# A change to a kernel

A Trainium2 kernel in Tile. Each change is traced through the code before it is run; then its result is given, and at the end why.

## The inputs

From the reference program:

~~~python
D_MODEL = 1024
BATCH = 1
SEQ = 1024
DEPTH = 2
GRID_W = 64
ROPE_THETA = 10000.0
EPS = 1e-6
NEG_INF = -1e30
Q_BLOCK = 128
MLA_HEADS = 4
MLA_Q_RANK = 192
MLA_KV_RANK = 128
MLA_NOPE_DIM = 64
MLA_ROPE_DIM = 32
MLA_V_DIM = 64
DIFF_HEADS = 4
DIFF_QK_DIM = 32
DIFF_V_DIM = 64
SWA_Q_HEADS = 4
SWA_KV_HEADS = 2
SWA_GROUP = SWA_Q_HEADS // SWA_KV_HEADS
SWA_HEAD_DIM = 64
WINDOW = 128
SWA_BLOCK = 128
NA_HEADS = 4
NA_HEAD_DIM = 64
NA_ROWS_MAX = 8
NA_COLS = 16
D_FF = 4 * D_MODEL
A_OUT = MLA_HEADS * MLA_V_DIM
B_OUT = DIFF_HEADS * DIFF_V_DIM
C_OUT = SWA_Q_HEADS * SWA_HEAD_DIM
D_OUT = NA_HEADS * NA_HEAD_DIM
MIX_WIDTH = A_OUT + B_OUT + C_OUT + D_OUT
IN_COLS = sum(IN_SPLIT_WIDTHS)
kernel_name = 'hybrid_parallel_head_group_encoder'
_drawn_inputs = setup_inputs
def setup_inputs(seed: int = 0) -> dict:
    key = jax.random.key(seed)
    ks = jax.random.split(key, 24)
    f32 = jnp.float32
    L = DEPTH
    def nrm(k, shape, scale):
        return jax.random.normal(k, shape, f32) * scale
    def gain(k, shape):
        return 1.0 + 0.05 * jax.random.normal(k, shape, f32)
    return {
        'x': nrm(ks[0], (BATCH, SEQ, D_MODEL), 1.0),
        'norm1_g': gain(ks[1], (L, D_MODEL)),
        'w_in': nrm(ks[2], (L, D_MODEL, IN_COLS), D_MODEL ** -0.5),
        'mla_q_norm_g': gain(ks[3], (L, MLA_Q_RANK)),
        'mla_w_uq': nrm(ks[4], (L, MLA_Q_RANK, MLA_HEADS * (MLA_NOPE_DIM + MLA_ROPE_DIM)), MLA_Q_RANK ** -0.5),
        'mla_kv_norm_g': gain(ks[5], (L, MLA_KV_RANK)),
        'mla_w_uk': nrm(ks[6], (L, MLA_KV_RANK, MLA_HEADS * MLA_NOPE_DIM), MLA_KV_RANK ** -0.5),
        'mla_w_uv': nrm(ks[7], (L, MLA_KV_RANK, MLA_HEADS * MLA_V_DIM), MLA_KV_RANK ** -0.5),
        'diff_lambda_q1': nrm(ks[8], (L, DIFF_QK_DIM), 0.1),
        'diff_lambda_k1': nrm(ks[9], (L, DIFF_QK_DIM), 0.1),
        'diff_lambda_q2': nrm(ks[10], (L, DIFF_QK_DIM), 0.1),
        'diff_lambda_k2': nrm(ks[11], (L, DIFF_QK_DIM), 0.1),
        'diff_subln_g': gain(ks[12], (L, DIFF_V_DIM)),
        'swa_sinks': nrm(ks[13], (L, SWA_Q_HEADS), 0.5),
        'na_rpb': nrm(ks[14], (L, NA_HEADS, 2 * NA_ROWS_MAX - 1, 2 * NA_COLS - 1), 0.1),
        'out_g_mla': gain(ks[15], (L, A_OUT)),
        'out_g_swa': gain(ks[16], (L, C_OUT)),
        'out_g_na': gain(ks[17], (L, D_OUT)),
        'w_out': nrm(ks[18], (L, MIX_WIDTH, D_MODEL), MIX_WIDTH ** -0.5),
        'norm2_g': gain(ks[19], (L, D_MODEL)),
        'w_up': nrm(ks[20], (L, D_MODEL, D_FF), D_MODEL ** -0.5),
        'w_down': nrm(ks[21], (L, D_FF, D_MODEL), D_FF ** -0.5),
        'final_norm_g': gain(ks[22], (D_MODEL,)),
    }
def setup_inputs(seed=0):
    import zlib
    import numpy as np
    out = dict(_drawn_inputs(seed))
    spreads = {}
    factors = {'mla_q_norm_g': 3.214,
     'diff_lambda_q1': 3.061,
     'diff_lambda_k1': 3.862,
     'diff_subln_g': 3.44,
     'swa_sinks': 8.0,
     'out_g_mla': 3.482,
     'out_g_swa': 3.324,
     'out_g_na': 3.584}
    for name, (base, spread) in spreads.items():
        noise = np.random.default_rng([zlib.crc32(name.encode()), seed]).standard_normal(out[name].shape)
        drawn = base * np.exp(spread * noise) if base else spread * noise
        out[name] = __import__('jax').numpy.asarray(drawn.astype(out[name].dtype))
    for name, factor in factors.items():
        out[name] = (out[name] * factor).astype(out[name].dtype)
    return out
~~~

## The kernel

This version passes the check below. Parts that the changes do not touch are left out, as marked.

~~~python
import math
from contextlib import ExitStack, contextmanager
from collections import deque
from itertools import chain
import numpy as np
import concourse.bass as bass
import concourse.tile as tile
from concourse import mybir
F = mybir.dt.float32
R = mybir.dt.float32r
I32 = mybir.dt.int32
AF = mybir.ActivationFunctionType
ALU = mybir.AluOpType
AX = mybir.AxisListType.X
P = 128
S = 1024
DM = 1024
EPS = 1e-6
NEG = -1e30
LAYERS = 2
T_CQ, T_CQR, T_CKV = 0, 1, 2
T_BQ, T_BK, T_BV = (3, 6), (4, 7), (5, 8)
T_DQ, T_DK, T_DV = (9, 12), (10, 13), (11, 14)
T_CQ2, T_CK, T_CV = (15, 16), 17, 18
def input_tiles():
    run = np.arange(P)
    def rope(c0, g, f):
        return c0 + np.arange(P).reshape(g, 2, f).transpose(1, 0, 2).ravel()
    cqr = np.full(P, -1)
    cqr[0:64] = np.arange(128, 192)
    cqr[64:80] = np.arange(320, 336)
    cqr[96:112] = np.arange(336, 352)
    b = [t for i in range(2) for t in (rope(352 + i * P, 4, 16), rope(608 + i * P, 4, 16), run + 864 + i * P)]
    d = [run + c + i * P for i in range(2) for c in (1632, 1888, 2144)]
    c = [rope(1120, 2, 32), rope(1248, 2, 32), rope(1376, 2, 32), run + 1504]
    return [run, cqr, run + 192] + b + d + c
def host_constants():
    t = np.arange(S, dtype=np.float32)
    def tables(dim):
        half = dim // 2
        ex = (np.arange(0, dim, 2, dtype=np.float32) / np.float32(dim)).astype(np.float64)
        inv = (1.0 / (10000.0 ** ex).astype(np.float32).astype(np.float64)).astype(np.float32)
        ang = (t[None, :] * inv[:, None]).astype(np.float64)
        row = np.arange(P) % half
        c, s = np.cos(ang).astype(np.float32)[row], np.sin(ang).astype(np.float32)[row]
        s = np.where(np.arange(P)[:, None] < 64, s, -s)
        return np.ascontiguousarray(c), np.ascontiguousarray(s)
    c32, s32 = tables(32)
    c64, s64 = tables(64)
    q, k = np.arange(P)[:, None], np.arange(P)[None, :]
    swa = np.zeros((P, 3, P), np.float32)
    swa[:, 0][k < q] = NEG
    swa[:, 2][k > q] = NEG
    return {"c32": c32, "s32": s32, "c64": c64, "s64": s64, "swa": swa, "ident": np.eye(P, dtype=np.float32)}
def neighbours():
    a = np.arange(P)
    q, k = a[:, None], a[None, :]
    r, c, rk, ck = q // 8, q % 8, k // 8, k % 8
    start = np.clip(r - 4, 0, 8)
    row_ok = (rk >= start) & (rk <= start + 7)
    out = np.full((P, 6, P), -1)
    for slot, ok in enumerate((row_ok & (ck >= c), row_ok, row_ok & (ck < c), row_ok, row_ok, row_ok)):
        at = (rk - r + 7) * 31 + 8 * (slot % 3 - 1) + ck - c + 15
        out[:, slot] = np.where(np.broadcast_to(ok, (P, P)), at, -1)
    return out
def tiles_of(w, k):
    n, rows, cols = w.shape
    return w.reshape(n, rows // (k * P), k, P, cols // P, P).transpose(0, 4, 1, 3, 2, 5)
def layout(i):
    def padded(a, axis):
        z = np.zeros([1 if n == axis else s for n, s in enumerate(a.shape)], a.dtype)
        return np.concatenate([a, z], axis)
    n = LAYERS
    out = host_constants()
    out["x"] = i["x"][0].T.reshape(8, P, S)
    out["w_in"] = tiles_of(padded(i["w_in"], 2)[:, :, np.concatenate(input_tiles())], 4)
    wo = i["w_out"].reshape(n, 8, P, DM)[:, [2, 3, 4, 5, 6, 7, 0, 1]].reshape(n, DM, DM)
    out["w_out"] = tiles_of(wo, 4)
    out["w_up"] = tiles_of(i["w_up"], 4)
# ... lines 80 to 82 left out
    cols += [uq[:, :, 2 * t:2 * t + 2, 0:64].reshape(n, 192, P) for t in range(2)]
    q = np.concatenate([np.stack(cols, 1), np.zeros((n, 3, 64, P), uq.dtype)], 2).reshape(n, 6, P, P)
    kv = [i[w][:, None, :, t * P:(t + 1) * P] for w in ("mla_w_uk", "mla_w_uv") for t in range(2)]
    w = np.concatenate([q] + kv + [np.zeros((n, 2, P, P), uq.dtype)], 1)
    out["w_lat"] = w.reshape(n, 3, 4, P, P).transpose(0, 1, 3, 2, 4)
    rpb = padded(i["na_rpb"].reshape(n, 4, 465), 2)
    rpb[..., 465] = NEG
    out["bias"] = rpb[..., neighbours()]
    col = lambda a: a.reshape(n, -1, P).transpose(2, 0, 1).reshape(P, -1)
    gq = np.concatenate([i["mla_q_norm_g"], np.zeros((n, 64), np.float32)], 1)
    sub = np.concatenate([i["diff_subln_g"]] * 2, 1)
    lam = np.stack([i["diff_lambda_" + s] for s in ("q1", "q2", "k1", "k2")], 1)
    wide = lambda a: np.broadcast_to(a.reshape(1, -1), (P, a.size))
    out["par"] = np.concatenate(
        [col(i["norm1_g"]), col(i["norm2_g"]), i["final_norm_g"].reshape(8, P).T]
        + [col(i["out_g_" + s]) for s in ("mla", "swa", "na")]
        + [col(i["mla_kv_norm_g"]), col(gq), col(sub), wide(i["swa_sinks"])], 1)
    out["lam"] = wide(lam)
    return {k: np.ascontiguousarray(v) for k, v in out.items()}
class Trunk:
    def __init__(self, ctx, tc, d, out):
        self.ctx, self.tc, self.nc, self.d, self.out = ctx, tc, tc.nc, d, out
        self.ahead, self.tails = 4, deque()
        pool = lambda **k: ctx.enter_context(tc.tile_pool(**k))
        self.const = pool(name="const", bufs=1)
        self.xp = pool(name="xp", bufs=8)
        self.big = pool(name="big", bufs=16)
        self.wp = pool(name="wp", bufs=3)
        self.cp = pool(name="cols", bufs=2)
        self.dram = pool(name="dram", bufs=1, space=bass.MemoryType.DRAM)
    def load(self, out, in_):
        self.nc.sync.dma_start(out, in_)
    def store(self, out, in_):
        self.nc.sync.dma_start(out, in_)
    def keep(self, out, in_):
        self.nc.sync.dma_start(out, in_)
    @contextmanager
    def banks(self, **n):
        self.phase = getattr(self, "phase", 0) + 1
        with self.tc.tile_pool(name=f"ps{self.phase}", bufs=1, space=bass.MemoryType.PSUM,
                               reuse_waits="tile") as self.psum:
            self.nbanks = n
            yield
    def bank(self, tag, shape=(P, 512)):
        return self.psum.tile(list(shape), F, tag=tag, bufs=self.nbanks[tag], name=tag)
    def mm_ps(self):
        return self.bank("mm")
    def big_tile(self, dt, name):
        return self.big.tile([P, S], dt, tag="big", name=name)
    def tt(self, out, a, b, op=ALU.mult, eng=None):
        (eng or self.nc.vector).tensor_tensor(out=out, in0=a, in1=b, op=op)
    def split(self, hi, lo, src, scale=None, eng=None):
        nc = self.nc
        if scale is None:
            nc.scalar.activation(hi, src, AF.Copy)
            self.tt(lo, src, hi.bitcast(F), ALU.subtract, eng)
        else:
            nc.scalar.activation(hi, src, AF.Copy, scale=scale)
            nc.vector.scalar_tensor_tensor(
                out=lo, in0=src, scalar=scale, in1=hi.bitcast(F), op0=ALU.mult, op1=ALU.subtract)
    def weights(self, src, pool=None, bufs=3):
        pool = pool or self.wp
        st = self.wp.tile([P, 4, P], F, tag="ws", bufs=2, name="ws")
        self.load(st, src)
        wh = pool.tile([P, 4, P], R, tag="wh", bufs=bufs, name="wh")
        wl = pool.tile([P, 4, P], R, tag="wl", bufs=bufs, name="wl")
        self.split(wh, wl, st, eng=self.nc.gpsimd)
        return [(wh[:, k], wl[:, k]) for k in range(4)]
    def wtile(self, src, **kw):
        return self.weights(src[0], **kw) + self.weights(src[1], **kw)
    def passes(self, ps, w, x, sl, start, stop):
        mm = self.nc.tensor.matmul
        mm(ps, w[0], x[0][:, sl], start=start, stop=False)
        mm(ps, w[0], x[1][:, sl], start=False, stop=False)
        mm(ps, w[1], x[0][:, sl], start=False, stop=stop)
    def product(self, ps, ws, xs, n, start=True, stop=True):
        last = len(ws) - 1
        for k, (w, x) in enumerate(zip(ws, xs)):
            self.passes(ps, w, x, slice(n * 512, n * 512 + 512), start and k == 0, stop and k == last)
    def several(self, srcs, xs, banks, ahead=None):
        for c in range(2):
            ws = ahead if ahead and c == 0 else [self.weights(s[c]) for s in srcs]
            for k in range(4):
                for w, b in zip(ws, banks):
                    for n in range(2):
                        self.passes(b[n], w[k], xs[4 * c + k], slice(n * 512, n * 512 + 512),
                                    c == 0 and k == 0, c == 1 and k == 3)
    def rsqrt_cols(self, ms):
        nc = self.nc
        n = ms.shape[1]
        r = self.cp.tile([P, n], F, tag="rs_r", name="rs_r")
        t = self.cp.tile([P, n], F, tag="rs_t", name="rs_t")
        nc.vector.tensor_scalar(r.bitcast(I32), ms.bitcast(I32), -0.5, 1597463007.0, ALU.mult, ALU.add)
        for _ in range(3):
            nc.vector.scalar_tensor_tensor(out=t, in0=r, scalar=-0.5, in1=r, op0=ALU.mult, op1=ALU.mult)
            self.tt(t, t, ms)
            nc.vector.scalar_tensor_tensor(out=r, in0=t, scalar=1.5, in1=r, op0=ALU.add, op1=ALU.mult)
        return r
    def rstd_cols(self, sq, count, rhs):
        nc = self.nc
        g = rhs.shape[1]
        ps = self.bank("mm", [P, 8 * g])
        for t in range(8):
            nc.tensor.matmul(ps[:, t * g:(t + 1) * g], sq[:, t * P:(t + 1) * P], rhs, start=True, stop=True)
        ms = self.cp.tile([P, 8 * g], F, tag="ms", name="ms")
        nc.vector.tensor_scalar(ms, ps, 1.0 / count, EPS, ALU.mult, ALU.add)
        return self.rsqrt_cols(ms)
    def rows_of(self, col, grid=False):
        n = col.shape[1]
        ps = self.bank("mm", [n, P])
        self.nc.tensor.transpose(ps, col, self.ident)
        sb = self.cp.tile([n, P], F, tag="rows", name="rows")
        self.nc.vector.tensor_copy(sb, ps)
        dr = self.dram.tile([n, P], F, tag="rows", bufs=4, name="drows")
        if grid:
            flat = dr.rearrange("a b -> (a b)").rearrange("(r b c) -> b r c", r=16, b=8)
            self.store(flat, sb.rearrange("b (r c) -> b r c", r=16))
        else:
            self.store(dr, sb)
        return dr
    def spread(self, dst, rows, j=0, g=1):
        src = rows.rearrange("(t g) p -> g t p", g=g)[j]
        n = dst.shape[0]
        self.load(dst.rearrange("p (t q) -> p t q", t=8), src.partition_broadcast(n))
    def spread_here(self, dst, col):
        for half in range(2):
            ps = self.mm_ps()
            for t in range(4):
                c = half * 4 + t
                self.nc.tensor.matmul(ps[:, t * P:(t + 1) * P], col[:, c:c + 1].broadcast_to([P, P]), self.ident,
                                      start=True, stop=True)
            self.nc.vector.tensor_copy(dst[:, half * 512:half * 512 + 512], ps)
    def setup(self):
        nc, d = self.nc, self.d
        tile = lambda shape, name, dt=F: self.const.tile(shape, dt, name=name)
        width = d["par"].shape[1]
        par = tile([P, width], "par")
        self.load(par, d["par"])
        self.ident = tile([P, P], "ident")
        self.load(self.ident, d["ident"])
        self.ones = tile([P, 2], "ones")
        nc.vector.memset(self.ones, 1.0)
        self.pairs = tile([P, 2], "pairs")
        nc.vector.memset(self.pairs, 0.0)
        nc.vector.memset(self.pairs[0:64, 0:1], 1.0)
        nc.vector.memset(self.pairs[64:128, 1:2], 1.0)
        self.rb = tile([P, S], "rb")
        self.zero = tile([P, 512], "zero", R)
        nc.vector.memset(self.zero.bitcast(F), 0.0)
        at = 0
        def take(*shape):
            nonlocal at
            n = math.prod(shape)
            v = par[:, at:at + n]
            at += n
            return v.rearrange("p (l k) -> p l k", l=shape[0]) if len(shape) > 1 else v
        L = LAYERS
        self.g1, self.g2, self.gfin = take(L, 8), take(L, 8), take(8)
        self.gout = {n: take(L, 2) for n in ("mla", "swa", "na")}
        self.gkv, self.gq, gsub, self.sink = take(L), take(L, 2), take(L), take(L, 4)
        lam = self.big_tile(F, "lam").rearrange("p (l f) -> p l f", l=L)[:, :, 0:256]
        self.load(lam[:, :, 0:128], d["lam"].rearrange("p (l f) -> p l f", l=L))
        self.gsub = tile([P, L], "g_sub")
        self.nlam = tile([P, L], "nlam")
        e = tile([P, L, 2], "lam_e")
        for l in range(L):
            li = 0.8 - 0.6 * math.exp(-0.3 * l)
            nc.vector.tensor_scalar(self.gsub[:, l:l + 1], gsub[:, l:l + 1], 1.0 - li, None, ALU.mult)
            v = lam[:, l, 128:192]
            self.tt(v, lam[:, l, 0:64], lam[:, l, 64:128])
            nc.vector.tensor_reduce(out=e[:, l], in_=v.rearrange("p (j f) -> p j f", j=2), axis=AX, op=ALU.add)
            nc.scalar.activation(e[:, l], e[:, l], AF.Exp)
            nc.vector.tensor_scalar(e[:, l, 0:1], e[:, l, 0:1], li, None, ALU.add)
            self.tt(self.nlam[:, l:l + 1], e[:, l, 1:2], e[:, l, 0:1], ALU.subtract)
    def squares(self, tiles, pool, tag, bufs):
        acc = None
        for x in tiles:
            s = pool.tile([P, S], F, tag=tag, bufs=bufs, name="sq")
            self.nc.scalar.activation(s, x, AF.Square)
            if acc is None:
                acc = s
            else:
                self.tt(acc, acc, s, ALU.add)
        return acc
    def normed(self, g, tile):
        xs = []
        for k in range(8):
            h, l = tile(f"xh{k}"), tile(f"xl{k}")
            self.split(h, l, self.x[k], scale=g[:, k:k + 1])
            xs.append((h, l))
        return xs
    def attention(self, l):
        nc, tc, d = self.nc, self.tc, self.d
        rb = self.rb
        sbuf = lambda name: tc.tile_pool(name=f"{name}{l}", bufs=1, reuse_waits="tile")
        w_in = lambda t: d["w_in"][l, t]
        dr = lambda shape, name: self.dram.tile(shape, F, tag=name, bufs=1, name=name)
        mix = [None] * 8
        qb, kb, vb = dr([2, 2, 2, 4, 16, S], "qb"), dr([2, 2, 2, 4, 16, S], "kb"), dr([4, P, 8, P], "vb")
        qd, kd, vd = dr([2, 2, P, S], "qd"), dr([2, 2, P, S], "kd"), dr([4, P, 8, P], "vd")
        qc, kc, vc = dr([2, 2, 2, 2, 32, S], "qc"), dr([2, 2, 2, 32, S], "kc"), dr([2, P, 8, P], "vc")
        lat, krd = dr([2, 3, P, S], "lat"), dr([2, 2, 16, S], "krd")
        qa = dr([2, 2, P, S], "qan"), dr([2, 2, 4, 16, S], "qar")
        ka, va = dr([2, 2, P, S], "kan"), dr([4, P, 8, P], "va")
        flat = lambda t: t.rearrange("a h g f s -> a (h g f) s")
        def evacs_b(t):
            return [self.ev_rope(tabs, flat(qb[:, t]), 32 ** -0.5), self.ev_rope(tabs, flat(kb[:, t]), None),
                    self.ev_plain(rb, None, self.to_values(vb[2 * t:2 * t + 2]))]
        def one(t, xs, ev):
            ws = self.wtile(w_in(t))
            for n in range(2):
                ps = self.mm_ps()
                self.product(ps, ws, xs, n)
                ev(n, ps)
        def proj_d():
            for t in range(2):
                one(T_DQ[t], xs, self.ev_grid(rb, self.to_parts(qd[:, t], 0.125)))
                yield True
                one(T_DK[t], xs, self.ev_grid(rb, self.to_parts(kd[:, t])))
                yield True
                one(T_DV[t], xs, self.ev_grid(rb, self.to_values(vd[2 * t:2 * t + 2])))
                yield True
        def proj_c():
            tabs = self.table("64", rb)
            for t in range(2):
                one(T_CQ2[t], xs, self.ev_rope(tabs, flat(qc[:, t]), 0.125))
                yield True
            one(T_CK, xs, self.ev_rope(tabs, flat(kc), None))
            yield True
            one(T_CV, xs, self.ev_plain(rb, None, self.to_values(vc)))
            yield True
        rows = []
        y = {"b": [], "d": [], "c": [], "a": []}
        with sbuf("att") as self.ap:
            with self.banks(mm=2, tr=2, sb=3, pv=1):
                with sbuf("proj") as self.pp:
                    first = [w_in(t) for t in (T_BQ[0], T_BK[0], T_BV[0])]
                    saved = d["x"]
                    if l == 0:
                        self.x = []
                        ahead = []
                        for k in range(8):
                            x = self.xp.tile([P, S], F, tag="x", name=f"x{k}")
                            self.load(x, d["x"][k])
                            self.x.append(x)
                            if k < 3:
                                ahead.append(self.weights(first[k][0]))
                    else:
                        saved = self.dram.tile([8, P, S], F, tag="saved", bufs=1, name="saved")
                        for k in range(8):
                            self.keep(saved[k], self.x[k])
                        ahead = None
                    xs = self.normed(self.g1[:, l], lambda n: self.big_tile(R, n))
                    def wave():
                        return [(self.bank(a), self.bank(b)) for a, b in (("sb", "sb"), ("sb", "tr"), ("tr", "pv"))]
                    banks = wave()
                    acc = self.squares(self.x, self.ap, "p", self.NP)
                    self.several(first, xs, banks, ahead)
                    self.spread_here(rb, self.rstd_cols(acc, DM, self.ones[:, 0:1]))
                    tabs = self.table("32", rb)
                    self.eng = nc.vector
                    for t in range(2):
                        for ev, b in zip(evacs_b(t), banks):
                            for n in range(2):
                                ev(n, b[n])
                        if t == 0:
                            banks = wave()
                            self.several([w_in(t) for t in (T_BQ[1], T_BK[1], T_BV[1])], xs, banks)
                        self.eng = nc.gpsimd
                    fill = chain(self.proj_latent(l, one, xs, rb, tabs, lat, krd, rows), proj_d())
                    self.weave(chain.from_iterable(self.attn_b(l, t, qb, kb, vb, y["b"]) for t in range(2)),
                               fill, self.RB, self.LB)
                    fill = chain(proj_c(), self.latent_up(l, lat, rows, qa, ka, va))
                    self.weave(self.attn_d(l, qd, kd, vd, y["d"]), fill, self.RD, self.LD)
                gout = lambda n: self.gout[n][:, l]
                self.tails.append(self.mix_b(mix, y["b"], self.gsub[:, l:l + 1]))
                self.tails.append(self.mix_group(mix, 4, y["d"], gout("na")))
                self.weave(self.attn_c(l, qc, kc, vc, y["c"]))
                self.tails.append(self.mix_group(mix, 2, y["c"], gout("swa")))
                self.weave(self.attn_a(l, qa, ka, krd, va, y["a"]))
                self.tails.append(self.mix_group(mix, 6, y["a"], gout("mla"), nc.vector))
            with self.banks(mm=8), sbuf("wo") as wo:
                held = deque()
                def rest():
                    ps, ws, n, x = held.popleft()
                    self.product(ps, ws, mix[6:], n, start=False)
                    sl = slice(n * 512, n * 512 + 512)
                    self.tt(x[:, sl], ps, x[:, sl], ALU.add)
                for m in range(8):
                    x = self.xp.tile([P, S], F, tag="x", name=f"x{m}")
                    self.load(x, saved[m])
                    self.x[m] = x
                    ws = self.wtile(d["w_out"][l, m], pool=wo, bufs=5)
                    for n in range(2):
                        self.tick()
                        if len(held) == 7:
                            self.drain()
                            rest()
                        ps = self.mm_ps()
                        self.product(ps, ws[:6], mix[:6], n, stop=False)
                        held.append((ps, ws[6:], n, x))
                while held:
                    rest()
    NP, RB, RD, LB, LD = 6, (2, 1), (3, 1), 100, 100
    def weave(self, main, fill=iter(()), ratio=(1, 0), lead=0):
        due = 0
        while True:
            with self.tc.high_priority(offset=lead):
                if next(main, None) is None:
                    break
            self.tick()
            due += ratio[1]
            while due >= ratio[0]:
                due -= ratio[0]
                next(fill, None)
        for _ in fill:
            pass
    def table(self, name, rb):
        out = []
        for n in "cs":
            t = self.pp.tile([P, S], F, tag="tab" + n, bufs=1, name="tab" + n)
            self.load(t, self.d[n + name])
            self.tt(t, t, rb)
            out.append(t)
        return out
    def part(self):
        return self.pp.tile([P, 512], F, tag="part", bufs=3, name="part")
    def both(self):
        return self.pp.tile([P, 2, 512], R, tag="both", bufs=2, name="both")
    def scaled(self, out, ps, scale, by):
        if scale is None:
            self.tt(out, ps, by)
        else:
            self.nc.vector.scalar_tensor_tensor(out=out, in0=ps, scalar=scale, in1=by, op0=ALU.mult, op1=ALU.mult)
    def emit_parts(self, src, dst, rows=slice(0, P), scale=None):
        b = self.both()
        self.split(b[rows, 0], b[rows, 1], src, scale, self.eng)
        for o, rr in dst:
            self.keep(o, b.bitcast(F)[rr])
    def ev_rope(self, tabs, dst, scale):
        def ev(n, ps):
            sl = slice(n * 512, n * 512 + 512)
            c, s = tabs
            t1, t2 = self.part(), self.part()
            self.scaled(t1, ps, scale, c[:, sl])
            self.scaled(t2[0:64], ps[64:128], scale, s[64:128, sl])
            self.scaled(t2[64:128], ps[0:64], scale, s[0:64, sl])
            self.tt(t1, t1, t2, ALU.add, self.eng)
            self.emit_parts(t1, [(dst[:, :, sl].rearrange("a p s -> p a s"), slice(0, P))])
        return ev
    def ev_plain(self, rb, scale, then):
        def ev(n, ps):
            y = self.part()
            self.scaled(y, ps, scale, rb[:, n * 512:n * 512 + 512])
            then(n, y)
        return ev
    def ev_grid(self, rb, then):
        ys = []
        def ev(n, ps):
            if n == 0:
                ys.extend([self.part(), self.part()])
            order = lambda t, i: t.rearrange("p (r b c) -> p b r c", b=8, c=8)[:, 4 * i:4 * i + 4]
            for i, y in enumerate(ys):
                self.tt(y.rearrange("p (b r c) -> p b r c", b=4, r=16)[:, :, n * 8:(n + 1) * 8],
                        order(ps, i), order(rb[:, n * 512:n * 512 + 512], i))
            if n == 1:
                for i, y in enumerate(ys):
                    then(i, y)
        return ev
    def to_parts(self, dst, scale=None):
        def then(n, y):
            sl = slice(n * 512, n * 512 + 512)
            self.emit_parts(y, [(dst[:, :, sl].rearrange("a p s -> p a s"), slice(0, P))], scale=scale)
        return then
    def to_values(self, dst):
        nc = self.nc
        def then(n, y):
            ps = self.mm_ps()
            for k in range(4):
                nc.tensor.transpose(ps[:, k * P:(k + 1) * P], y[:, k * P:(k + 1) * P], self.ident)
            src = ps.rearrange("p (k h d) -> p h k d", k=4, h=2)
            b = self.both()
            v = b.rearrange("p h (k e) -> p h k e", k=4)
            nc.scalar.activation(v[..., 0:64], src, AF.Copy)
            self.tt(v[..., 64:128], src, v.bitcast(F)[..., 0:64], ALU.subtract)
            self.keep(dst[:, :, n * 4:n * 4 + 4].rearrange("h p k e -> p h (k e)"), b.bitcast(F))
        return then
    def latent_parts(self, y, g, rows, n, dst, squares):
        nc = self.nc
        sl = slice(n * 512, n * 512 + 512)
        sq = self.part()
        nc.scalar.activation(sq[:rows], y[:rows], AF.Square)
        ps = self.bank("mm", [P, 4])
# ... lines 476 to 479 left out
        self.emit_parts(y[:rows], [(dst[:, :rows, sl].rearrange("a p s -> p a s"), slice(0, rows))],
                        slice(0, rows), g[:rows])
    def proj_latent(self, l, one, xs, rb, tabs, lat, krd, rows_out):
        nc = self.nc
        squares = [self.col("sq%d" % i, 8) for i in range(3)]
        for i, t, g in ((0, T_CQ, self.gq[:, l, 0:1]), (2, T_CKV, self.gkv[:, l:l + 1])):
            one(t, xs, self.ev_plain(rb, None, lambda n, y: self.latent_parts(y, g, P, n, lat[:, i], squares[i])))
            yield True
        c, s = tabs
        def ev(n, ps):
            sl = slice(n * 512, n * 512 + 512)
            y, t2 = self.part(), self.part()
            self.tt(y[0:64], ps[0:64], rb[0:64, sl])
            self.tt(y[64:112], ps[64:112], c[64:112, sl])
            self.tt(t2[64:80], ps[96:112], s[96:112, sl])
            self.tt(t2[96:112], ps[64:80], s[64:80, sl])
            self.tt(y[64:80], y[64:80], t2[64:80], ALU.add)
            self.tt(y[96:112], y[96:112], t2[96:112], ALU.subtract)
            self.emit_parts(y[64:112], [
                (krd[:, 0, :, sl].rearrange("a p s -> p a s"), slice(64, 80)),
                (krd[:, 1, :, sl].rearrange("a p s -> p a s"), slice(96, 112))], slice(64, 112))
            self.latent_parts(y, self.gq[:, l, 1:2], 64, n, lat[:, 1], squares[1])
        one(T_CQR, xs, ev)
        q, k = squares[0], squares[2]
        self.tt(q, q, squares[1], ALU.add)
        for m, count in ((q, 192), (k, 128)):
            nc.vector.tensor_scalar(m, m, 1.0 / count, EPS, ALU.mult, ALU.add)
            rows_out.append(self.rows_of(self.rsqrt_cols(m)))
        yield True
    def latent_up(self, l, lat, rows, qa, ka, va):
        nc, d = self.nc, self.d
        rq, rkv = self.big_tile(F, "rq"), self.big_tile(F, "rkv")
        self.spread(rq, rows[0])
        self.spread(rkv, rows[1])
        parts = []
        for i, r in ((0, P), (1, 64), (2, P)):
            p = []
            for j in range(2):
                t = self.big_tile(R, "latp")
                self.load(t.bitcast(F)[:r], lat[j, i, :r])
                p.append(t[:r])
            parts.append(tuple(p))
        tabs = self.table("32", rq)
        scale = 96 ** -0.5
        (qn, qr), kn = qa, ka
        low = lambda w: (w[0][:64], w[1][:64])
        def two(ws, xs, ev):
            for n in range(2):
                ps = self.mm_ps()
                self.product(ps, ws, xs, n)
                ev(n, ps)
        w0 = self.weights(d["w_lat"][l, 0])
        two([w0[0], low(w0[1])], parts[0:2],
            self.ev_rope(tabs, qr.rearrange("a h g f s -> a (h g f) s"), scale))
        yield True
        plain = lambda r, s, dst: self.ev_plain(r, s, self.to_parts(dst))
        two([w0[2], low(w0[3])], parts[0:2], plain(rq, scale, qn[:, 0]))
        yield True
        w1 = self.weights(d["w_lat"][l, 1])
        two(w1[2:3], parts[2:3], plain(rkv, None, kn[:, 0]))
        yield True
        w2 = self.weights(d["w_lat"][l, 2])
        for t in range(2):
            two(w2[t:t + 1], parts[2:3], self.ev_plain(rkv, None, self.to_values(va[2 * t:2 * t + 2])))
            yield True
        two([w1[0], low(w1[1])], parts[0:2], plain(rq, scale, qn[:, 1]))
        yield True
        two(w1[3:4], parts[2:3], plain(rkv, None, kn[:, 1]))
        yield True
    def stack(self, dt=R):
        return self.xp.tile([P, S], dt, tag="x", name="stack")
    def col(self, tag, n=1):
        return self.cp.tile([P, n], F, tag=tag, bufs=4, name=tag)
    def pv_out(self, pv, y, j, half, grid=False):
        t = self.ap.tile([P, 512], R, tag="ptl", bufs=3, name="pvt").bitcast(F)[0:64]
        self.nc.scalar.activation(t, pv[64:128], AF.Copy)
        a, b, o = pv[0:64], t, y[j * 64:(j + 1) * 64]
        if grid:
            a, b = (v.rearrange("p (b r c) -> p b r c", b=4, r=16) for v in (a, b))
            o = o.rearrange("p (r b c) -> p b r c", b=8, c=8)[:, 4 * half:4 * half + 4]
        else:
            o = o[:, half * 512:half * 512 + 512]
        self.tt(o, a, b, ALU.add)
    def denominators(self, z, dst, grid=False):
        r = self.col("rz", 8)
        self.nc.vector.reciprocal(r, z)
        rows = self.rows_of(r, grid)
        yield
        self.spread(dst, rows)
        yield
    def times(self, y, rz, eng=None):
        self.tt(y, y, rz, eng=eng or self.nc.gpsimd)
        yield
    def tick(self):
        while self.tails:
            if next(self.tails[0], self) is not self:
                return
            self.tails.popleft()
    def drain(self):
        while self.tails:
            self.tick()
    def rz_tile(self):
        return self.ap.tile([P, S], F, tag="rz", bufs=2, name="rz")
    def ypair(self):
        return self.ap.tile([P, S], F, tag="y", bufs=2, name="y")
    def ptile(self):
        return self.ap.tile([P, S], F, tag="p", bufs=self.NP, name="p")
    def vtile(self, src):
        v = self.ap.tile([P, 8, P], R, tag="v", bufs=2, name="v")
        self.load(v.bitcast(F), src)
        return v
    def transposed(self, w):
        return [self.ap.tile([P, 512], R, tag=n, bufs=3, name=n)[:, :w] for n in ("pth", "ptl")]
    def softmax(self, passes, qt, z):
        nm, p = self.col("nm", 2), self.ptile()
# ... lines 595 to 603 left out
        self.nc.scalar.activation(p, p, AF.Exp, bias=nm[:, 1:2], scale=-1.0, accum_out=z)
# ... lines 605 to 623 left out
        def step(job, j):
            t = self.bank("tr")
            for k in range(2):
                for i, p in enumerate(job[0]):
                    nc.tensor.transpose(t[:, k * 256 + i * P:k * 256 + (i + 1) * P],
                                        p[:, (j * 2 + k) * P:(j * 2 + k + 1) * P], self.ident)
            h, lo = self.transposed(512)
            self.split(h, lo, t)
            ready.append((job, j, h, lo))
            if len(ready) > 1:
                product(*ready.pop(0))
# ... lines 635 to 650 left out
    def attn_b(self, l, t, qb, kb, vb, out):
        nc = self.nc
        pair = {}
        def head(h2):
            if h2 == 0:
                pair["y"], pair["rz"] = self.ypair(), self.rz_tile()
            y, rz = pair["y"], pair["rz"]
            qk = []
            for c in range(2):
                g = h2 * 2 + c
                q, k = self.stack(), self.stack()
                qf, kf = q.bitcast(F), k.bitcast(F)
                for i, (a, b) in enumerate(((0, 0), (0, 1), (1, 0))):
                    self.load(qf[i * 32:(i + 1) * 32], qb[a, t, :, g])
                    self.load(kf[i * 32:(i + 1) * 32], kb[b, t, :, g])
                qk.append([(q[0:96], k[0:96])])
            v = self.vtile(vb[2 * t + h2])
            z = [self.col("z0", 8), self.col("z1", 8)]
            def probs(qt):
                ps = []
                for c in range(2):
                    ps.append(self.softmax(qk[c], qt, z[c][:, qt:qt + 1]))
                c = self.col("cb")
                nc.vector.reciprocal(c, z[1][:, qt:qt + 1])
                nc.vector.tensor_scalar(c, c, z[0][:, qt:qt + 1], self.nlam[:, l:l + 1], ALU.mult, ALU.mult)
                nc.scalar.activation(ps[1], ps[1], AF.Copy, scale=c)
                self.tt(ps[0], ps[0], ps[1], ALU.add, nc.gpsimd)
                return ps[0]
            def done():
                self.tails.append(self.denominators(z[0], rz[h2 * 64:(h2 + 1) * 64]))
            return probs, v, y, h2, done
        yield from self.dense([lambda h2=h2: head(h2) for h2 in range(2)])
        self.tails.append(self.sub_norm(pair["y"], pair["rz"], out))
    def sub_norm(self, y, rz, out):
        nc = self.nc
        self.tt(y, y, rz, eng=nc.gpsimd)
# ... lines 687 to 693 left out
        rb = self.rz_tile()
# ... lines 695 to 697 left out
        self.tt(y, y, rb, eng=nc.gpsimd)
        kept = self.dram.tile([P, S], F, tag="yb", bufs=2, name="yb")
        self.keep(kept, y)
        out.append(kept)
        yield
    def attn_a(self, l, qa, kn, krd, va, ys):
        qn, qr = qa
        out = []
        def head(h):
            t, h2 = divmod(h, 2)
            if h2 == 0:
                out.append((self.ypair(), self.rz_tile()))
            y, rz = out[t]
            tl = []
            for nope, rope in (((qn[0, t], qr[0, :, h])), (kn[0, t], krd[0]),
                               (qn[1, t], qr[1, :, h]), (kn[1, t], krd[1])):
                s = self.stack()
                self.load(s.bitcast(F)[0:64], nope[h2 * 64:(h2 + 1) * 64])
                self.load(s.bitcast(F)[64:96], rope)
                tl.append(s[0:96])
            qh, kh, ql, kl = tl
            passes = [(qh, kh), (qh, kl), (ql, kh)]
            v = self.vtile(va[h])
            z = self.col("za", 8)
            def probs(qt):
                return self.softmax(passes, qt, z[:, qt:qt + 1])
            def done():
                self.tails.append(self.denominators(z, rz[h2 * 64:(h2 + 1) * 64]))
                if h2:
                    self.tails.append(self.times(y, rz, self.nc.vector))
            return probs, v, y, h2, done
        yield from self.dense([lambda h=h: head(h) for h in range(4)])
        ys += [y for y, _ in out]
    def banded(self, qs, qhi, kk, kl, v, y, j, finish, grid=False):
        nc = self.nc
        mm = nc.tensor.matmul
        tiles, pair = {}, {}
        def score(i):
            if i % 2 == 0:
                pair["p"] = self.ptile()
            at = i % 2 * 512
            lo, hi = max(i - 1, 0), min(i + 1, 7)
            ks = slice(lo * P, (hi + 1) * P)
            s0, w = at + (lo - i + 1) * P, (hi - lo + 1) * P
            ps = self.bank("sb")[:, :w]
            mm(ps, qs[:, i * P:(i + 1) * P], kk[:, ks], start=True, stop=False)
            mm(ps, qhi[:, i * P:(i + 1) * P], kl[:, ks], start=False, stop=True)
            tiles[i] = pair["p"][:, at:at + 384]
            finish(ps, pair["p"][:, s0:s0 + w], i)
        def parts(kb):
            t = self.bank("tr")
            i0, i1 = max(kb - 1, 0), min(kb + 1, 7)
            for i in range(i0, i1 + 1):
                nc.tensor.transpose(t[:, (i - i0) * P:(i - i0 + 1) * P],
                                    tiles[i][:, (kb - i + 1) * P:(kb - i + 2) * P], self.ident)
            w = (i1 - i0 + 1) * P
            h, l = self.transposed(w)
            self.split(h, l, t[:, :w])
            return h, l, i0, i1
        def apply(pv, half, kb, part):
            h, l, i0, i1 = part
            q0, q1 = max(i0, half * 4), min(i1, half * 4 + 3) + 1
            src = slice((q0 - i0) * P, (q1 - i0) * P)
            dst = pv[:, (q0 - half * 4) * P:(q1 - half * 4) * P]
            mm(dst, v[:, kb], h[:, src], start=False, stop=False)
            mm(dst, v[:, kb], l[:, src], start=False, stop=kb == 4 + 3 * half)
        for i in range(self.ahead):
            score(i)
        yield True
        pv = self.zeroed()
        held = []
        for kb in range(8):
            if kb + self.ahead < 8:
                score(kb + self.ahead)
            part = parts(kb)
            if kb in (3, 4):
                held.append(part)
            if kb <= 4:
                apply(pv, 0, kb, part)
            else:
                apply(pv, 1, kb, part)
            if kb == 4:
                self.pv_out(pv, y, j, 0, grid)
                pv = self.zeroed()
                for i, p in enumerate(held):
                    apply(pv, 1, 3 + i, p)
            yield True
        self.pv_out(pv, y, j, 1, grid)
    def zeroed(self):
        pv = self.bank("pv")
        self.nc.tensor.matmul(pv, self.zero[:, 0:P], self.zero, start=True, stop=False)
        return pv
    def attn_d(self, l, qd, kd, vd, ys):
        nc = self.nc
        for t in range(2):
            y, rz = self.ypair(), self.rz_tile()
            kl = self.stack()
            self.load(kl.bitcast(F), kd[1, t])
            for h2 in range(2):
                h = 2 * t + h2
                bias = self.ap.tile([P, 6, P], F, tag="bias", bufs=1, name="bias")
                self.load(bias, self.d["bias"][l, h])
                kk, qs = self.stack(), self.stack()
                rows = slice(h2 * 64, (h2 + 1) * 64)
                for i in range(2):
                    self.load(kk.bitcast(F)[i * 64:(i + 1) * 64], kd[0, t, rows])
                    self.load(qs.bitcast(F)[i * 64:(i + 1) * 64], qd[i ^ h2, t, rows])
                v = self.vtile(vd[h])
                z = self.col("z0", 8)
                def finish(ps, p, i):
                    b0 = {0: 4, 7: 3}.get(i, 0)
                    w = ps.shape[1]
                    nm = self.col("nb")
                    nc.vector.tensor_tensor_reduce(
                        out=p, in0=ps, in1=bias[:, b0:b0 + w // P].rearrange("p a b -> p (a b)"),
                        scale=-1.0, scalar=3e38, op0=ALU.add, op1=ALU.min, accum_out=nm)
                    nc.scalar.activation(p, p, AF.Exp, bias=nm, scale=-1.0, accum_out=z[:, i:i + 1])
                yield from self.banded(qs, qs[rows], kk, kl[rows], v, y, h2, finish, True)
                self.tails.append(self.denominators(z, rz[h2 * 64:(h2 + 1) * 64], True))
            self.tails.append(self.times(y, rz))
            ys.append(y)
    def attn_c(self, l, qc, kc, vc, ys):
        nc = self.nc
        mask = self.ap.tile([P, 6, P], F, tag="bias", bufs=1, name="mask")[:, 0:3]
        self.load(mask, self.d["swa"])
        for kv in range(2):
            kk, kl = self.stack(), self.stack()
            for i in range(2):
                self.load(kk.bitcast(F)[i * 64:(i + 1) * 64], kc[0, :, kv])
            self.load(kl.bitcast(F)[0:64], kc[1, :, kv])
            v = self.vtile(vc[kv])
            y, rz = self.big_tile(F, "yc"), self.rz_tile()
            for g in range(2):
                h = kv * 2 + g
                qs = self.stack()
                for i in range(2):
                    self.load(qs.bitcast(F)[i * 64:(i + 1) * 64], qc[i, kv, :, g])
                z, es = self.col("z0", 8), self.col("z1", 8)
                sink = self.sink[:, l, h:h + 1]
                def finish(ps, p, i):
                    w = ps.shape[1]
                    s0 = 1 if i == 0 else 0
                    m, nm = self.col("mx"), self.col("nb")
                    nc.vector.tensor_tensor_reduce(
                        out=p, in0=ps, in1=mask[:, s0:s0 + w // P].rearrange("p a b -> p (a b)"),
                        scale=1.0, scalar=-3e38, op0=ALU.add, op1=ALU.max, accum_out=m)
                    nc.vector.tensor_scalar(nm, m, sink, -1.0, ALU.max, ALU.mult)
                    nc.scalar.activation(p, p, AF.Exp, bias=nm, accum_out=z[:, i:i + 1])
                    nc.scalar.activation(es[:, i:i + 1], sink, AF.Exp, bias=nm)
                yield from self.banded(qs, qs[0:64], kk, kl[0:64], v, y, g, finish)
                self.tt(z, z, es, ALU.add)
                self.tails.append(self.denominators(z, rz[g * 64:(g + 1) * 64]))
            self.tails.append(self.times(y, rz))
            ys.append(y)
    def mixed(self, y, g):
        h, l = self.big_tile(R, "mixh"), self.big_tile(R, "mixl")
        self.split(h, l, y, scale=g)
        return h, l
    def mix_b(self, mix, ys, g):
        for t, y in enumerate(ys):
            yt = self.rz_tile()
            self.load(yt, y)
            yield
            mix[t] = self.mixed(yt, g)
            yield
    def mix_group(self, mix, k0, ys, g, eng=None):
        acc = self.squares(ys, self.ap, "rz", 2)
        yield
        r = self.rstd_cols(acc, 256, self.ones[:, 0:1])
        yield
        r = self.rows_of(r)
        yield
        rb = self.rz_tile()
        self.spread(rb, r)
        yield
        for t, y in enumerate(ys):
            self.tt(y, y, rb, eng=eng or self.nc.gpsimd)
            yield
        for t, y in enumerate(ys):
            mix[k0 + t] = self.mixed(y, g[:, t:t + 1])
            yield
    def mlp(self, l):
        nc, tc, d = self.nc, self.tc, self.d
        rb = self.rb
        with self.banks(mm=8), tc.tile_pool(name=f"mlp{l}", bufs=1, reuse_waits="tile") as mp:
            def evac(h, lo, n, ps):
                sl = slice(n * 512, n * 512 + 512)
                r = mp.tile([P, 512], F, tag="r", bufs=2, name="r")
                nc.vector.scalar_tensor_tensor(out=r, in0=ps, scalar=0.0, in1=rb[:, sl],
                                               op0=ALU.max, op1=ALU.mult)
                a = mp.tile([P, 512], F, tag="a", bufs=2, name="a")
                nc.scalar.activation(a, r, AF.Square)
                nc.scalar.activation(h[:, sl], r, AF.Square)
                self.tt(lo[:, sl], a, h.bitcast(F)[:, sl], ALU.subtract)
            act = lambda: (self.big_tile(R, "ah"), self.big_tile(R, "al"))
            xs = self.normed(self.g2[:, l], lambda n: mp.tile([P, S], R, tag=n, name=n))
            first = [(self.mm_ps(), self.mm_ps()) for _ in range(3)]
            self.several([d["w_up"][l, f] for f in range(3)], xs, first)
            acc = self.squares(self.x, mp, "sq", 3)
            self.spread_here(rb, self.rstd_cols(acc, DM, self.ones[:, 0:1]))
            for g in range(8):
                acts = []
                for f in range(4):
# ... lines 901 to 904 left out
                    for n in range(2):
                        if ws is None:
                            ps = first[f][n]
                        else:
                            ps = self.mm_ps()
                            self.product(ps, ws, xs, n)
                        evac(h, lo, n, ps)
                    acts.append((h, lo))
                for m in range(8):
                    ws = self.weights(d["w_down"][l, m, g])
                    for n in range(2):
                        ps = self.mm_ps()
                        self.product(ps, ws, acts, n)
                        sl = slice(n * 512, n * 512 + 512)
                        self.tt(self.x[m][:, sl], ps, self.x[m][:, sl], ALU.add)
    def finish(self):
        nc = self.nc
        with self.banks(mm=8), self.tc.tile_pool(name="fin", bufs=1, reuse_waits="tile") as fp:
            acc = self.squares(self.x, fp, "sq", 3)
            self.spread_here(self.rb, self.rstd_cols(acc, DM, self.ones[:, 0:1]))
            for k in range(8):
                eng = nc.vector
                eng.scalar_tensor_tensor(out=self.x[k], in0=self.x[k], scalar=self.gfin[:, k:k + 1], in1=self.rb,
                                         op0=ALU.mult, op1=ALU.mult)
                self.store(self.out[k], self.x[k])
    def run(self):
        self.setup()
        for l in range(LAYERS):
            self.attention(l)
            self.mlp(l)
        self.finish()
NAMES = [
# ... lines 937 to 941 left out
def kernel(**inputs):
# ... lines 943 to 947 left out
    for n, a in given.items():
        arrays["in_" + n] = a
        d[n] = nc.dram_tensor("in_" + n, a.shape, F, kind="ExternalInput").ap()
    out = nc.dram_tensor("out", (8, P, S), F, kind="ExternalOutput").ap()
# ... lines 952 to 957 left out
~~~

## The check

Each version is built for the chip and then run in the instruction-level simulator with its race detector on. The run must end, and the outputs must be finite and agree with the reference within bounds. A version can fail by a data race, a semaphore race, a deadlock, NaN or inf, wrong values, a read of memory that it has not written, or a refusal by the build. The simulator fills memory that was never written with NaN and refuses most reads of bytes that still belong to an earlier tile. Tile gives a tile its slot at its first write; tiles of one tag take their slots in the order in which the code first writes them, while other ready work may be reordered; a deadlock over slots is found when the kernel is built.

## Change 1, to the kernel above

~~~diff
--- before.py
+++ after.py
@@ -48,9 +48,9 @@
     c32, s32 = tables(32)
     c64, s64 = tables(64)
     q, k = np.arange(P)[:, None], np.arange(P)[None, :]
-    swa = np.zeros((P, 3, P), np.float32)
-    swa[:, 0][k < q] = NEG
-    swa[:, 2][k > q] = NEG
+    swa = np.zeros((P, 768), np.float32)
+    swa[:, 0:P][k < q] = NEG
+    swa[:, 640:768][k > q] = NEG
     return {"c32": c32, "s32": s32, "c64": c64, "s64": s64, "swa": swa, "ident": np.eye(P, dtype=np.float32)}
 def neighbours():
     a = np.arange(P)
@@ -227,8 +227,10 @@
         nc.vector.memset(self.pairs[0:64, 0:1], 1.0)
         nc.vector.memset(self.pairs[64:128, 1:2], 1.0)
         self.rb = tile([P, S], "rb")
-        self.zero = tile([P, 512], "zero", R)
-        nc.vector.memset(self.zero.bitcast(F), 0.0)
+        swa = tile([P, 768], "swa", R)
+        self.load(swa.bitcast(F), d["swa"])
+        self.zero = swa[:, P:640]
+        self.swa = swa.bitcast(F)
         at = 0
         def take(*shape):
             nonlocal at
@@ -314,7 +316,7 @@
         rows = []
         y = {"b": [], "d": [], "c": [], "a": []}
         with sbuf("att") as self.ap:
-            with self.banks(mm=2, tr=2, sb=3, pv=1):
+            with self.banks(mm=1, tr=2, sb=3, pv=2):
                 with sbuf("proj") as self.pp:
                     first = [w_in(t) for t in (T_BQ[0], T_BK[0], T_BV[0])]
                     saved = d["x"]
@@ -349,18 +351,31 @@
                             banks = wave()
                             self.several([w_in(t) for t in (T_BQ[1], T_BK[1], T_BV[1])], xs, banks)
                         self.eng = nc.gpsimd
-                    fill = chain(self.proj_latent(l, one, xs, rb, tabs, lat, krd, rows), proj_d())
+                    gout = lambda n: self.gout[n][:, l]
+                    fill = chain(self.proj_latent(l, one, xs, rb, tabs, lat, krd, rows), proj_d(), proj_c())
                     self.weave(chain.from_iterable(self.attn_b(l, t, qb, kb, vb, y["b"]) for t in range(2)),
                                fill, self.RB, self.LB)
-                    fill = chain(proj_c(), self.latent_up(l, lat, rows, qa, ka, va))
-                    self.weave(self.attn_d(l, qd, kd, vd, y["d"]), fill, self.RD, self.LD)
-                gout = lambda n: self.gout[n][:, l]
-                self.tails.append(self.mix_b(mix, y["b"], self.gsub[:, l:l + 1]))
-                self.tails.append(self.mix_group(mix, 4, y["d"], gout("na")))
-                self.weave(self.attn_c(l, qc, kc, vc, y["c"]))
-                self.tails.append(self.mix_group(mix, 2, y["c"], gout("swa")))
+                    def group_c():
+                        yield from self.attn_c(l, qc, kc, vc, y["c"])
+                        self.tails.append(self.mix_group(mix, 2, y["c"], gout("swa")))
+                    def group_d():
+                        yield from self.attn_d(l, qd, kd, vd, y["d"])
+                        self.tails.append(self.mix_group(mix, 4, y["d"], gout("na")))
+                    def both():
+                        c, d = group_c(), group_d()
+                        while True:
+                            r = [next(g, None) for g in (d, c)]
+                            if not any(r):
+                                return
+                            self.tick()
+                            yield True
+                    self.tails.append(self.mix_b(mix, y["b"], self.gsub[:, l:l + 1]))
+                    self.ahead = 2
+                    self.weave(both(), self.latent_up(l, lat, rows, qa, ka, va), self.RD, self.LD)
                 self.weave(self.attn_a(l, qa, ka, krd, va, y["a"]))
                 self.tails.append(self.mix_group(mix, 6, y["a"], gout("mla"), nc.vector))
+                while None in mix[:6]:
+                    self.tick()
             with self.banks(mm=8), sbuf("wo") as wo:
                 held = deque()
                 def rest():
@@ -383,7 +398,7 @@
                         held.append((ps, ws[6:], n, x))
                 while held:
                     rest()
-    NP, RB, RD, LB, LD = 6, (2, 1), (3, 1), 100, 100
+    NP, RB, RD, LB, LD = 6, (4, 3), (5, 1), 100, 100
     def weave(self, main, fill=iter(()), ratio=(1, 0), lead=0):
         due = 0
         while True:
@@ -818,15 +833,15 @@
             ys.append(y)
     def attn_c(self, l, qc, kc, vc, ys):
         nc = self.nc
-        mask = self.ap.tile([P, 6, P], F, tag="bias", bufs=1, name="mask")[:, 0:3]
-        self.load(mask, self.d["swa"])
+        mask = bass.AP(self.swa.tensor, self.swa.offset, [list(self.swa.ap[0]), [320, 3], [1, P]])
         for kv in range(2):
             kk, kl = self.stack(), self.stack()
             for i in range(2):
                 self.load(kk.bitcast(F)[i * 64:(i + 1) * 64], kc[0, :, kv])
             self.load(kl.bitcast(F)[0:64], kc[1, :, kv])
-            v = self.vtile(vc[kv])
-            y, rz = self.big_tile(F, "yc"), self.rz_tile()
+            v = self.big_tile(R, "vc").rearrange("p (k e) -> p k e", k=8)
+            self.load(v.bitcast(F), vc[kv])
+            y, rz = self.big_tile(F, "yc"), self.big_tile(F, "rzc")
             for g in range(2):
                 h = kv * 2 + g
                 qs = self.stack()
@@ -839,8 +854,8 @@
                     s0 = 1 if i == 0 else 0
                     m, nm = self.col("mx"), self.col("nb")
                     nc.vector.tensor_tensor_reduce(
-                        out=p, in0=ps, in1=mask[:, s0:s0 + w // P].rearrange("p a b -> p (a b)"),
-                        scale=1.0, scalar=-3e38, op0=ALU.add, op1=ALU.max, accum_out=m)
+                        out=p.rearrange("p (a b) -> p a b", b=P), in0=ps.rearrange("p (a b) -> p a b", b=P),
+                        in1=mask[:, s0:s0 + w // P], scale=1.0, scalar=-3e38, op0=ALU.add, op1=ALU.max, accum_out=m)
                     nc.vector.tensor_scalar(nm, m, sink, -1.0, ALU.max, ALU.mult)
                     nc.scalar.activation(p, p, AF.Exp, bias=nm, accum_out=z[:, i:i + 1])
                     nc.scalar.activation(es[:, i:i + 1], sink, AF.Exp, bias=nm)
~~~

### Trace

1. The hunks, in order.
- `host_constants`: `swa` becomes [128, 768], with NEG triangles in columns 0:128 and 640:768 and zeros between.
- `setup`: the `zero` tile and its memset go. A const tile `swa` (R) is loaded through `bitcast(F)`, and `self.zero = swa[:, P:640]`.
- `banks`: tag `mm` 2→1, `pv` 1→2; `tr` 2 and `sb` 3 stay.
- `attention`: `proj_c` joins the first fill. `attn_d` and `attn_c` run interleaved in `both()`, with `latent_up` as fill and `ahead = 2`. `mix_b` is queued earlier and a tick loop follows `attn_a`. Tags touched include `x`, `big`, `p`, `pv`, `mm`, `rz`, `y`, `z0`, `pth`/`ptl`, `v` and `bias`.
- Constants: `RB` (4,3), `RD` (5,1).
- `attn_c`: `mask` becomes a hand-built AP on `swa`; `v` and `rz` move to tag `big`; the `tensor_tensor_reduce` operands become 3-D.

2. Mask and zeros. The AP has dims `[320, 3], [1, P]`, so its blocks start at columns 0, 320 and 640 and the last ends at 768, the row's end. Block 1 (320:448) holds zeros. Tile 0 takes `s0 = 1`, `w = 256`, blocks 1 and 2; tile 7 takes blocks 0 and 1. `self.zero` is 512 columns, 128:640, all zero, written by the `setup` load before `zeroed` reads it. The step of 320 is an element step along the partition, as the Trainium skill ("SBUF — State Buffer") has it for later dims, and the pattern stays inside the row. The load is F to F, so no cast is involved. The values match the old mask.

3. PSUM. The bank sum is 1+2+3+2 = 8. `wave()` uses sb×3, tr×2, pv×1, all within counts.

4. Can `mm=1` form a cycle? In `one`, `ev(n, ps)` may call `to_values`, which runs `ps = self.mm_ps()`. In `ev_plain` the old `ps` is last read by `self.scaled(y, ps, ...)` before `then(n, y)`, so the bank frees first. In `ev_grid` both `tt` reads come before `then`. In the T_CQR `ev`, every `ps` read precedes `latent_parts` and its `self.bank("mm", [P, 4])`. `rstd_cols`, `rows_of` and `spread_here` each read their bank before the next is taken. One bank only serialises the work here.

5. `pv=2` under `both()`. Each `banded` holds one `pv` at a time, and `pv_out` reads it before the next `zeroed()`. Round r calls d, then c, and each head takes 9 rounds. Round 2: D, then C, take the two banks. Round 6 (kb=4): D reads out its bank and takes a third tile, which reuses D's bank; C does the same. Two tiles live, two banks.

6. Tag `p`, NP=6. `score(i)` takes a tile at even i. With `ahead = 2` the takes are round 1 (tiles 0,1), kb=0 (2,3), kb=2 (4,5) and kb=4 (6,7). At kb=4 `parts(4)` reads tiles 3 to 5, so pairs (2,3), (4,5), (6,7) are live: 3 per stream, 6 together. With `ahead = 2`, 6 is the exact fit.

7. Tags `pth`/`ptl`, bufs 3. D's held kb=3 part is ptl #1, C's held kb=3 part is #2 and D's kb=4 part is #3. D's `pv_out` then takes `tag="ptl", bufs=3, name="pvt"` as #4 while `held` still owes `apply(pv, 1, 3 + i, p)`. Is a slot free?
- #1 and #3 are read again by D's held applies. These write the new `pv` from `zeroed()`.
- #2 is read again by C's held apply at its kb=4.
- All three slots are therefore taken when `pvt` needs one.

8. Can D's held applies run first? They need D's new `pv`, the third tile of the tag. Bank A holds D's old `pv`, whose readers are `activation(t, pv[64:128], AF.Copy)` and the following `tt`. That activation is the first write of `pvt` and needs the ptl slot. Bank B holds C's old `pv`, which frees only after C's `pv_out`. So #1 and #3 stay held until a `pv` bank frees.

9. Can C free a bank or #2? C's old `pv` still needs `apply(pv, 0, 4, part)`, which reads C's kb=4 part, ptl #5. C's `pv_out` then needs its own `pvt`, ptl #6. Tiles of one tag are first written in code order, so #5 and #6 come after #4, and no slot is free for them in any case. #2 is released only by C's held apply on C's new `pv`, the fourth of the tag, behind the third.

10. The cycle: `pvt` #4 waits for a ptl slot. Each of #1, #2, #3 waits on an apply into a new `pv`. Each new `pv` waits for bank A or B. Bank A waits on #4 and bank B on #5 and #6. No reordering of ready work breaks this. Did earlier parts leave a slot? The kb=2 parts are read once and freed, but those slots are the ones #1 to #3 occupy.

11. Check against the old counts. A single stream held kb=3 and kb=4 as two ptl tiles, `pvt` took the third slot, and the lone `pv` bank freed after `pv_out`. The constant 3 was exact for one stream. The second stream's held kb=3 part is a fourth live tile. The point of failure is round 6 of the first heads of layer 0.

12. Tag `x`, bufs 8. `attn_d` holds `kl`, `kk`, `qs` and `attn_c` holds `kk`, `kl`, `qs`, which makes 6; the old `self.x` tiles are last read by `normed` and `squares`. This fits.

13. Tag `big`, 16 slots. The 16 `xs` tiles are last read by `proj_c`, now inside the first weave, whose closing `for _ in fill` finishes it. In `both()` the demand through round 6 is `vc`, `yc`, 4 from `mix_b`, and `rq`, `rkv` plus 6 `latp` from the fill at round 5: 14. `rzc` gets its slot at `spread`, later. At kv=1, round 19, `latent_up` still holds its 8 (it needs 7 steps, 35 rounds). The 8, 4 mix tiles, the first `yc`, the new `vc`, `yc` and `rzc` reach 16, a tight fit that lies after round 6.

14. Tags `rz` and `z0`. `rz = self.rz_tile()` in `attn_d` is first written only in `denominators`, so `mix_b`'s `yt` tiles pass through before it. `z0` has 4 slots for two streams. Does `mix_b` see `y["b"]` filled? The `sub_norm` tails precede it in the deque and `enumerate(ys)` starts at its first tick.

15. SBUF. `swa` adds 3072 − 2048 = 1024 bytes per partition, and `proj` stays open as it did over `attn_d`. The full total cannot be formed, so a refusal for space is possible but not shown. The deciding lines of `dense`, `softmax`, `sub_norm` and `latent_parts` are left out and are not relied on.

16. Weighing. The mask values, `mm`, `p` and `x` close. The ptl and pv cycle of steps 7 to 10 follows from printed lines on every schedule, and slot deadlocks are found at build. A space or operand refusal is only possible, and the `big` pressure comes later. The forecast is a deadlock over `ptl` slots reported when the kernel is built.

Verdict before the run: it deadlocks (chance of passing: 6 in 100).

### Result

The version deadlocked.

~~~text
DeadlockException: Deadlock detected!
Tile v_4499 (needed by I-4500, InstDMACopy from kernel.py::114) is waiting for a slot of tag 'v' (without tag= or offset=, a tile's tag is its name) of pool 'att0' (bufs=2); all of that tag's slots are held by v_3649, v_4096.
Tile pv_3977 (needed by I-3978, InstMatmult from kernel.py::803) is waiting for a slot of tag 'pv' (without tag= or offset=, a tile's tag is its name) of pool 'ps1' (bufs=2); all of that tag's slots are held by pv_3700, pv_3718.
Tile stack_4494 (needed by I-4496, InstDMACopy from kernel.py::114) is waiting for a slot of tag 'x' of pool 'xp' (bufs=8); all of that tag's slots are held by stack_3639, stack_3665, stack_3666, stack_4090, stack_4091, stack_4116, stack_4489, stack_4493.
Tile ws_6839 (needed by I-6840, InstDMACopy from kernel.py::114) is waiting for a slot of tag 'ws' (without tag= or offset=, a tile's tag is its name) of pool 'wp' (bufs=2); all of that tag's slots are held by ws_6778, ws_6784.
Tile bias_4491 (needed by I-4492, InstDMACopy from kernel.py::114) is waiting for a slot of tag 'bias' (without tag= or offset=, a tile's tag is its name) of pool 'att0' (bufs=1); all of that tag's slots are held by bias_4088.
Tile p_4177 (needed by I-4182, InstCustomDveAnt from kernel.py::826) is waiting for a slot of tag 'p' (without tag= or offset=, a tile's tag is its name) of pool 'att0' (bufs=6); all of that tag's slots are held by p_3811, p_3828, p_3957, p_3983, p_4099, p_4121.
Tile pth_3997 (needed by I-3999, InstActivation from kernel.py::137) is waiting for a slot of tag 'pth' (without tag= or offset=, a tile's tag is its name) of pool 'att0' (bufs=3); all of that tag's slots are held by pth_3864, pth_3883, pth_3968.
Tile tr_4037 (needed by I-4038, InstMatmult from kernel.py::766) is waiting for a slot of tag 'tr' (without tag= or offset=, a tile's tag is its name) of pool 'ps1' (bufs=2); all of that tag's slots are held by tr_3993, tr_4018.
[cut]
~~~

## Why change 1 failed

Another version passed the same check. Against the failing version (the hunks that bear on the fault; 5 others are left out):

~~~diff
--- before.py
+++ after.py
@@ -316,7 +316,7 @@
         rows = []
         y = {"b": [], "d": [], "c": [], "a": []}
         with sbuf("att") as self.ap:
-            with self.banks(mm=1, tr=2, sb=3, pv=2):
+            with self.banks(mm=2, tr=2, sb=3, pv=1):
                 with sbuf("proj") as self.pp:
                     first = [w_in(t) for t in (T_BQ[0], T_BK[0], T_BV[0])]
                     saved = d["x"]
@@ -340,42 +340,33 @@
                     banks = wave()
                     acc = self.squares(self.x, self.ap, "p", self.NP)
                     self.several(first, xs, banks, ahead)
-                    self.spread_here(rb, self.rstd_cols(acc, DM, self.ones[:, 0:1]))
+                    with tc.high_priority(offset=200):
+                        self.spread_here(rb, self.rstd_cols(acc, DM, self.ones[:, 0:1]))
                     tabs = self.table("32", rb)
                     self.eng = nc.vector
                     for t in range(2):
                         for ev, b in zip(evacs_b(t), banks):
+                            raw = self.ptile()
                             for n in range(2):
-                                ev(n, b[n])
+                                sl = slice(n * 512, n * 512 + 512)
+                                nc.scalar.activation(raw[:, sl], b[n], AF.Copy)
+                                ev(n, raw[:, sl])
                         if t == 0:
                             banks = wave()
                             self.several([w_in(t) for t in (T_BQ[1], T_BK[1], T_BV[1])], xs, banks)
                         self.eng = nc.gpsimd
-                    gout = lambda n: self.gout[n][:, l]
-                    fill = chain(self.proj_latent(l, one, xs, rb, tabs, lat, krd, rows), proj_d(), proj_c())
+                    fill = chain(self.proj_latent(l, one, xs, rb, tabs, lat, krd, rows), proj_d())
                     self.weave(chain.from_iterable(self.attn_b(l, t, qb, kb, vb, y["b"]) for t in range(2)),
                                fill, self.RB, self.LB)
-                    def group_c():
-                        yield from self.attn_c(l, qc, kc, vc, y["c"])
-                        self.tails.append(self.mix_group(mix, 2, y["c"], gout("swa")))
-                    def group_d():
-                        yield from self.attn_d(l, qd, kd, vd, y["d"])
-                        self.tails.append(self.mix_group(mix, 4, y["d"], gout("na")))
-                    def both():
-                        c, d = group_c(), group_d()
-                        while True:
-                            r = [next(g, None) for g in (d, c)]
-                            if not any(r):
-                                return
-                            self.tick()
-                            yield True
-                    self.tails.append(self.mix_b(mix, y["b"], self.gsub[:, l:l + 1]))
-                    self.ahead = 2
-                    self.weave(both(), self.latent_up(l, lat, rows, qa, ka, va), self.RD, self.LD)
+                    fill = chain(proj_c(), self.latent_up(l, lat, rows, qa, ka, va))
+                    self.weave(self.attn_d(l, qd, kd, vd, y["d"]), fill, self.RD, self.LD)
+                gout = lambda n: self.gout[n][:, l]
+                self.tails.append(self.mix_b(mix, y["b"], self.gsub[:, l:l + 1]))
+                self.tails.append(self.mix_group(mix, 4, y["d"], gout("na")))
+                self.weave(self.attn_c(l, qc, kc, vc, y["c"]))
+                self.tails.append(self.mix_group(mix, 2, y["c"], gout("swa")))
                 self.weave(self.attn_a(l, qa, ka, krd, va, y["a"]))
                 self.tails.append(self.mix_group(mix, 6, y["a"], gout("mla"), nc.vector))
-                while None in mix[:6]:
-                    self.tick()
             with self.banks(mm=8), sbuf("wo") as wo:
                 held = deque()
                 def rest():
~~~

The rule comes from the check's terms: a tile gets its slot at its first write, and one tag's tiles are first written in code order; each part here keeps its slot until its last read.

`banded` keeps the kb=3 and kb=4 parts in `held` and re-reads them only after `pv = self.zeroed()`. Under `both()`, D's kb=3, C's kb=3 and D's kb=4 parts fill all 3 slots of `pth` and `ptl`. These are likely pth_3864, pth_3883 and pth_3968.

- D's `pv_out` needs a fourth `ptl` slot for `pvt`, so D's bank stays held.
- C's kb=4 part (likely pth_3997) gets no slot, so C's bank stays held.
- D's new `pv` (likely pv_3977) waits on pv_3700 and pv_3718.
- The held applies that would free a slot need a new `pv`, which closes the cycle.

No `ptl` line appears before the cut; that link rests on the code. The `v`, `x`, `ws`, `bias`, `p` and `tr` waits are likely backlog.

The repair drops `both()` and weaves `attn_d` and `attn_c` one after the other, with `pv=1`. The same `banded` lines are then protected by the count: two held parts plus `pvt` make 3. This is a cure.

On a chip. The build stops while the instructions are being ordered, so no program exists and nothing reaches a chip.

The trace in hindsight. Steps 7 to 10 decided it: three held parts fill the slots, and each waits on a new `pv`.

Step 5 is false in "takes a third tile, which reuses D's bank": that tile gets no bank, as step 8 found and the `pv` wait shows. The trace counted only `ptl`; the printed message names `pth`, filled by the same three parts.

Step 4 leaned on left-out lines of `latent_parts`, where its `mm` bank is read, so step 15 is false in saying that those lines are not relied on.

`mm=1` and the 16-slot `big` count of step 13 stay open: this version did not run. Whether the passing version keeps the mask AP lies in the hunks left out. The passing version drops the overlap of `mix_b` with `latent_up` behind that count.

To carry over. When two generators that share pool tags are interleaved, add up per tag the tiles both hold across a yield, the further tiles that the running one holds at once within its step (here D's kb=4 part), plus temporaries borrowing the tag (`pvt` in `ptl`), and compare the sum with `bufs`. Then check whether the reads that free them wait on a slot of another tag.
